# A change to a kernel

A Trainium2 kernel in Tile. Each change is traced through the code before it is run; then its result is given, and at the end why.

## The inputs

From the reference program:

~~~python
D_MODEL = 2048
BATCH = 1
SEQ = 256
DEPTH = 1
N_META = 16
N_HEADS = 16
HEAD_DIM = 128
D_ATTN = N_HEADS * HEAD_DIM
KV_RANK = 256
IDX_HEADS = 8
IDX_DIM = 64
TOPK_MAX = 256
POOL_WINDOWS = (2, 4, 8, 16)
N_POOL_GROUPS = 4
D_POOL = D_MODEL // 2
POOL_GROUP = D_POOL // N_POOL_GROUPS
D_FF = 4 * D_MODEL
Q_BLOCK = 128
EPS = 1e-6
SPLIT_SIZES = (D_ATTN, KV_RANK, IDX_HEADS * IDX_DIM, IDX_DIM, IDX_HEADS, D_POOL, D_MODEL, D_MODEL)
N_IN = sum(SPLIT_SIZES)
kernel_name = "hybrid_dsa_multiscale_pool_gated"
_drawn_inputs = setup_inputs
def setup_inputs(seed: int = 0) -> dict:
    key = jax.random.key(seed)
    ks = jax.random.split(key, 17)
    f32 = jnp.float32
    def nrm(k, shape, fan_in):
        return jax.random.normal(k, shape, f32) * (fan_in ** -0.5)
    def gain(k, shape):
        return 1.0 + 0.02 * jax.random.normal(k, shape, f32)
    return {
        "x": jax.random.normal(ks[0], (BATCH, SEQ, D_MODEL), f32),
        "meta_tokens": jax.random.normal(ks[1], (N_META, D_MODEL), f32),
        "norm_mix_g": gain(ks[2], (DEPTH, D_MODEL)),
        "w_in": nrm(ks[3], (DEPTH, D_MODEL, N_IN), D_MODEL),
        "kv_norm_g": gain(ks[4], (DEPTH, KV_RANK)),
        "idx_k_norm_g": gain(ks[5], (DEPTH, IDX_DIM)),
        "w_uk": nrm(ks[6], (DEPTH, N_HEADS, KV_RANK, HEAD_DIM), KV_RANK),
        "w_uv": nrm(ks[7], (DEPTH, N_HEADS, KV_RANK, HEAD_DIM), KV_RANK),
        "w_attn_o": nrm(ks[8], (DEPTH, D_ATTN, D_MODEL), D_ATTN),
        "w_pool": nrm(ks[9], (DEPTH, N_POOL_GROUPS, POOL_GROUP, POOL_GROUP), POOL_GROUP),
        "pool_scale": gain(ks[10], (DEPTH, D_POOL)),
        "w_pool_o": nrm(ks[11], (DEPTH, D_POOL, D_MODEL), D_POOL),
        "w_out": nrm(ks[12], (DEPTH, D_MODEL, D_MODEL), D_MODEL),
        "norm_mlp_g": gain(ks[13], (DEPTH, D_MODEL)),
        "w_mlp_in": nrm(ks[14], (DEPTH, D_MODEL, D_FF), D_MODEL),
        "w_mlp_out": nrm(ks[15], (DEPTH, D_FF, D_MODEL), D_FF),
        "final_norm_g": gain(ks[16], (D_MODEL,)),
    }
def setup_inputs(seed=0):
    import zlib
    import numpy as np
    out = dict(_drawn_inputs(seed))
    spreads = {}
    factors = {'norm_mix_g': 3.267,
     'kv_norm_g': 8.0,
     'idx_k_norm_g': 4.654,
     'pool_scale': 18.448,
     'norm_mlp_g': 10.769,
     'final_norm_g': 8.441}
    for name, (base, spread) in spreads.items():
        noise = np.random.default_rng([zlib.crc32(name.encode()), seed]).standard_normal(out[name].shape)
        drawn = base * np.exp(spread * noise) if base else spread * noise
        out[name] = __import__('jax').numpy.asarray(drawn.astype(out[name].dtype))
    for name, factor in factors.items():
        out[name] = (out[name] * factor).astype(out[name].dtype)
    return out
~~~

## The kernel

This version passes the check below. Parts that the changes do not touch are left out, as marked.

~~~python
# ... lines 1 to 4 stand in the diff
from concourse.masks import make_identity
from concourse._compat import with_exitstack
F32 = mybir.dt.float32
F32R = mybir.dt.float32r
AF = mybir.ActivationFunctionType
ALU = mybir.AluOpType
AX = mybir.AxisListType
PSUM = bass.MemoryType.PSUM
P = 128
D = 2048
KC = D // P
S = 256
NM = 16
L = S + NM
# ... lines 19 to 22 left out
IDIM = 64
TOPK = L // 4
# ... lines 25 to 27 left out
EPS = 1e-6
# ... lines 29 to 32 left out
C_KI = C_QI + IH * IDIM
C_P = C_KI + IDIM + IH
C_GA = C_P + NG * GRP
C_GB = C_GA + D
N0 = NM + P
N1 = L
SC = N0 + N1
NEG = -1.5e38
REPL = -3.0e38
BIG = 3.0e38
NSLOT = 40
NPLAIN = 18
RAW_BUFS = 3
# ... lines 46 to 54 stand in the diff
        self.low = min(self.low, len(self.free))
        return t
    def put(self, t):
        self.free.append(t)
def flat(slot):
    return slot.rearrange("p a b -> p (a b)")
@with_exitstack
def decoder_layer(ctx, tc, x, meta, g_mix, w_in, kv_g, ik_g, w_uk, w_uv, w_ao, w_pool,
                  pool_scale, w_po, w_out, g_mlp, w1, w2, g_fin, out):
    nc = tc.nc
    x, out, w_in, w_ao, w_po, w_out, w1, w2 = x[0], out[0], w_in[0], w_ao[0], w_po[0], w_out[0], w1[0], w2[0]
    w_uk, w_uv, w_pool = w_uk[0], w_uv[0], w_pool[0]
    act = ctx.enter_context(tc.tile_pool(name="act", bufs=1))
# ... lines 68 to 81 stand in the diff
    def mbank():
        return pm.tile([P, 512], F32, tag="m", name="m")
    def split_psum(dst, ps, n, rows=P):
        A.copy(dst[:rows, 0, :n], ps)
        V.tensor_tensor(out=dst[:rows, 1, :n], in0=ps, in1=dst.bitcast(F32)[:rows, 0, :n], op=ALU.subtract)
    def split_sbuf(dst, src, n):
        A.copy(dst[:, 0, :n], src)
        V.tensor_tensor(out=dst[:, 1, :n], in0=src, in1=dst.bitcast(F32)[:, 0, :n], op=ALU.subtract)
    def split_scaled(dst, ps, n, col):
        A.activation(dst[:, 0, :n], ps, AF.Copy, scale=col)
        V.scalar_tensor_tensor(out=dst[:, 1, :n], in0=ps, scalar=col, in1=dst.bitcast(F32)[:, 0, :n],
                               op0=ALU.mult, op1=ALU.subtract)
    def split_stages(dst, src, n):
        return [lambda: A.copy(dst[:, 0, :n], src),
                lambda: V.tensor_tensor(out=dst[:, 1, :n], in0=src, in1=dst.bitcast(F32)[:, 0, :n],
                                        op=ALU.subtract)]
    def pair(ps, dst=None):
        b = evp.tile([P, S], F32, tag="b", bufs=3, name="b")
        t = evp.tile([P, S], F32, tag="t", bufs=5, name="t") if dst is None else dst
        return t, [lambda: A.copy(b, ps[:, 1]),
                   lambda: V.tensor_tensor(out=t, in0=ps[:, 0], in1=b, op=ALU.add)]
    def split_pair(dst, ps):
        t, st = pair(ps)
        return st + split_stages(dst, t, S)
    def wave(jobs):
        for w in range(max(len(st) + j for j, st in enumerate(jobs))):
            for j, st in enumerate(jobs):
                if 0 <= w - j < len(st):
                    st[w - j]()
    def mm3(ps, wh, wl, xh, xl, first, last):
        T.matmul(ps, wh, xh, start=first, stop=False)
        T.matmul(ps, wh, xl, start=False, stop=False)
        T.matmul(ps, wl, xh, start=False, stop=last)
    ident = cst.tile([P, P], F32, name="ident")
    dup = cst.tile([IDIM, P], F32, name="dup")
    ones = cst.tile([P, P], F32, name="ones")
    V.memset(ones, 1.0)
    make_identity(nc, ident)
    xs = [[plain.get() for _ in range(4)] for _ in range(2)]
    ms = [plain.get() for _ in range(4)]
    def load_x(dst, s):
        for t in range(2):
            nc.sync.dma_start(out=flat(dst[t][s])[:, 0:512], in_=x[t * P:(t + 1) * P, s * 512:(s + 1) * 512])
    def gain_rows(g):
        return g.rearrange("o (c p) -> (o c) p", p=P)
    grow = cst.tile([KC, P], F32, name="grow")
    A.dma_start(out=grow, in_=gain_rows(g_mix))
    grow2 = cst.tile([27, P], F32, name="grow2")
    for s in range(4):
        G.dma_start(out=flat(ms[s])[0:NM, 0:512], in_=meta[:, s * 512:(s + 1) * 512])
    G.dma_start(out=grow2[0:16, :], in_=gain_rows(g_mlp))
    G.dma_start(out=grow2[16:24, :], in_=gain_rows(pool_scale))
    G.dma_start(out=grow2[24:26, :], in_=gain_rows(kv_g))
    G.dma_start(out=grow2[26:27, 0:IDIM], in_=ik_g)
    G.dma_start(out=grow2[26:27, IDIM:P], in_=ik_g)
    gcol = cst.tile([P, 43], F32, name="gcol")
    units = deque()
    loading = [None]
    blocks = []
    class Block:
# ... lines 142 to 147 stand in the diff
            blocks.append(Block(u, src, shape, mm, pops))
        return blocks[-len(halves)]
    def load_unit(part=None):
        if units:
            if not part:
                u = units.popleft()
                u["raw"] = wraw.tile([P, 2048], F32, tag="raw", name="raw")
                loading[0] = u
            u = loading[0]
            if part is None:
                u["load"](u["raw"])
            else:
                u["load"](u["raw"], (2 * part, 2 * part + 2))
# ... lines 161 to 168 left out
    def split_block(b, i):
# ... lines 170 to 178 left out
        else:
            hi = wsp.tile([P, 1024], F32R, tag="hi", name="hi")
            lo = wsp.tile([P, 1024], F32R, tag="lo", name="lo")
            hv = hi[:, 0:a * n].rearrange("p (a n) -> p a n", a=a)
            lv = lo[:, 0:a * n].rearrange("p (a n) -> p a n", a=a)
            if i == 0:
                for kk in range(a):
                    A.copy(hv[:, kk], src[:, kk])
                    V.tensor_tensor(out=lv[:, kk], in0=src[:, kk], in1=hv.bitcast(F32)[:, kk], op=ALU.subtract)
                b.hi, b.lo = hv, lv
                return
            A.copy(hv, src)
            if POOL_FROM <= i < POOL_TO and a == 2:
                for e, kk in ((G, 1), (V, 0)):
                    e.tensor_tensor(out=lv[:, kk], in0=src[:, kk], in1=hv.bitcast(F32)[:, kk], op=ALU.subtract)
# ... lines 194 to 199 stand in the diff
    pools = deque()
    gates = deque()
    pool_a, pool_b = [], []
    def pop_side():
        if pool_b:
            pool_b.pop()()
        if pool_a:
            pool_b.append(pool_a.pop()())
        if side:
            if side[0][1] is None or side[0][1]():
                side.popleft()[0]()
        elif pools:
            pool_a.append(pool_tile(pools.popleft()))
        elif gates and not pool_b:
            sigmoid(gates.popleft())
    def w_unit(w, k0, c0, ncol, mm, last=False):
        def load(raw, ks=(0, 4)):
            a, b = ks
            nc.sync.dma_start(out=raw[:, a * ncol:b * ncol].rearrange("p (k n) -> p k n", n=ncol),
                              in_=w[(k0 + a) * P:(k0 + b) * P, c0:c0 + ncol].rearrange("(k p) n -> p k n", p=P))
# ... lines 220 to 226 stand in the diff
            def go(hi, lo):
                if k == 0:
                    st["ps"] = [gbank() for _ in range(tiles)]
                wides = [wide is not None and wide[j] for j in range(tiles)]
                pss = [st["ps"][j][:, 0:L] if wides[j] else st["ps"][j].rearrange("p (a n) -> p a n", a=2)
                       for j in range(tiles)]
                todo = [(j, kk) for j in range(tiles) for kk in range(2)]
                if k == 0 and lead:
                    todo.sort(key=lambda jk: jk[1])
                for j, kk in todo:
                    ps = pss[j]
                    xt, o = rhs(k + kk)
                    wh, wl = hi[:, kk, j * P:(j + 1) * P], lo[:, kk, j * P:(j + 1) * P]
                    f, l = k + kk == 0, k + kk == nk - 1
                    if wides[j]:
                        mm3(ps, wh, wl, xt[:, 0, :], xt[:, 1, :], f, l)
                    else:
# ... lines 244 to 250 stand in the diff
            b = w_unit(w, 4 * u, c0, ncol, mm, u == nk // 4 - 1)
            first = first or b
        return first
    def slab_n(w, k_base, c0, lhs, nk, done):
        st = {}
        def mm(k):
            kb = k - k_base
            def go(hi, lo):
                if kb == 0:
                    st["ps"] = [gbank() for _ in range(2)]
                for t in range(2):
                    ps = st["ps"][t]
                    for kk in range(2):
                        xh, xl = lhs(kb + kk, t)
                        f, l = kb + kk == 0, kb + kk == nk - 1
                        T.matmul(ps, xh, hi[:, kk], start=f, stop=False)
                        T.matmul(ps, xh, lo[:, kk], start=False, stop=False)
                        T.matmul(ps, xl, hi[:, kk], start=False, stop=l)
                if kb + 2 == nk:
                    wave([done(t, st["ps"][t]) for t in range(2)])
            return go
        first = None
        for u in range(nk // 4):
            b = w_unit(w, k_base + 4 * u, c0, 512, mm, u == nk // 4 - 1)
            first = first or b
        return first
    def slab_last(w, k_base, c0, lhs, nk, done):
        kept = []
        def half_mm(ps, t, i, c=slice(0, 512)):
            hi, lo = ([w[:, c] for w in part] for part in kept[i])
            for kk in range(2):
                xh, xl = lhs(2 * i + kk, t)
# ... lines 283 to 286 left out
        ps = []
        def mm(k):
            i = (k - k_base) // 2
            def go(hi, lo):
                if i == 0:
                    ps.extend(gbank() for _ in range(3))
                kept.append((hi, lo) if isinstance(hi, list) else ([hi[:, 0], hi[:, 1]], [lo[:, 0], lo[:, 1]]))
                half_mm(ps[0], 0, i)
                if i == nk // 2 - 1:
                    done(0, [ps[0][:, 0:256], ps[0][:, 256:512]])
                    for h in range(2):
                        for n in range(nk // 2):
                            half_mm(ps[1 + h][:, 0:256], 1, n, slice(256 * h, 256 * h + 256))
                    done(1, [ps[1][:, 0:256], ps[2][:, 0:256]])
# ... lines 301 to 321 left out
    def push_kv_norm():
        env = {}
# ... lines 324 to 346 left out
        def s4():
            kvf = kvraw["t"]
            for cc in range(2):
                t = slots.get()
                split_sbuf(t, kvf[:, cc, :], L)
                ckv.append(t)
            for k in ("sq", "r"):
                plain.put(env[k])
            plain.put(kvraw["t"])
        for f in (s0, s1, s2, s2b, s2c, s3, s4):
            push(f)
    def done_a2(j, ps):
        if j < 2:
            t = slots.get()
            qi.append(t)
            return split_pair(t, ps)
        kw["raw"] = plain.get()
        push_index()
        return [lambda: A.copy(kw["raw"][:, 0, :], ps)]
    bias = cst.tile([P, SC], F32, name="bias")
    SEC = ((0, N0), (N0 + 4, N1))
    def push_index():
        env = {}
        def s1():
            raw = kw["raw"]
            ps = mbank()
            for t in range(2):
                T.transpose(ps[:, t * P:(t + 1) * P], raw[:, 0, NM + t * P:NM + (t + 1) * P], ident)
            for t in range(2):
                A.activation(wn[t], ps[:, t * P + IDIM:t * P + IDIM + IH], AF.Copy, scale=r_w[:, t:t + 1])
            V.tensor_tensor(out=raw[0:IDIM, 1, :], in0=raw[0:IDIM, 0, :], in1=rbc[0:IDIM], op=ALU.mult)
        def s1b():
            env["sq"] = plain.get()
            A.activation(env["sq"][0:IDIM, 0, :], kw["raw"][0:IDIM, 1, :], AF.Square)
        def s2():
            raw = kw["raw"]
# ... lines 383 to 407 left out
        def score(h):
            def go():
                rl = flat(env["rl"][h % 2])
                b = (h % 2) * IDIM
                q, k = qi[h // 2], kw["k"]
                ps = mbank()
                for t, c0, n in ((0, 0, N0), (1, N0, N1)):
                    qh = q[b:b + IDIM, 0, t * P:(t + 1) * P]
                    ql = q[b:b + IDIM, 1, t * P:(t + 1) * P]
                    mm3(ps[:, c0:c0 + n], qh, ql, k[b:b + IDIM, 0, 0:n], k[b:b + IDIM, 1, 0:n], True, True)
                for t, c0, n in ((0, 0, N0), (1, N0, N1)):
                    A.activation(rl[:, c0:c0 + n], ps[:, c0:c0 + n], AF.Relu, scale=r_i[:, t:t + 1])
                if h > 0:
                    acc(h - 1)
            return go
        def acc(h):
# ... lines 424 to 444 left out
        def rnd(r):
            last = (r + 1) * 8 > TOPK
            def go():
                work = flat(env["work"])
                for t in range(2):
                    w0, n = SEC[t]
                    V.max(env["m8"][t], work[:, w0:w0 + n])
                    if last:
                        V.memset(env["m8"][t][:, TOPK % 8:8], BIG)
                        n += 8 - TOPK % 8
                    V.match_replace(work[:, w0:w0 + n], env["m8"][t], work[:, w0:w0 + n], REPL)
# ... lines 456 to 477 left out
    def kv_block(m):
        def load(raw):
            for kind, w in ((0, w_uk), (1, w_uv)):
                nc.sync.dma_start(out=raw[:, kind * 512:(kind + 1) * 512].rearrange("p (a e) -> p a e", e=DH),
                                  in_=w[2 * m:2 * m + 2].rearrange("h (c p) e -> p (h c) e", p=P))
        def go(hi, lo):
            hi = hi.rearrange("p k (h c e) -> p k h c e", h=2, c=2)
            lo = lo.rearrange("p k (h c e) -> p k h c e", h=2, c=2)
# ... lines 486 to 506 left out
        at, pops = KV_AT, 0
# ... lines 508 to 511 left out
    def push_attention():
        env = {}
        def s1(h):
            def go():
# ... lines 516 to 524 left out
                st = stp.tile([P, 8], F32, tag="st", name="st")
# ... lines 526 to 532 left out
        def s1b(h):
            sm, st = env[h]
            f = flat(sm)
            for t, c0, n in ((0, 0, N0), (1, N0, N1)):
                A.activation(f[:, c0:c0 + n], f[:, c0:c0 + n], AF.Exp, bias=st[:, t:t + 1],
                             accum_out=st[:, 2 + t:3 + t])
        def s2(h):
            sm, st = env[h]
# ... lines 541 to 544 left out
        def s3(h):
            def go():
# ... lines 547 to 564 left out
        def s4(h):
            def go():
# ... lines 567 to 585 left out
        def both(f, g):
            def go():
                for h in (f, g):
                    if h is not None:
                        h()
# ... lines 591 to 597 left out
    def done_q(s):
        def go(j, ps):
            t = slots.get()
            def last():
                qT[4 * s + j] = t
            return split_pair(t, ps) + [last]
# ... lines 604 to 612 left out
    def done_ga(s):
        def go(j, ps):
            if j % 2 == 0:
                ga.append(plain.get())
            return scaled_pair(half(ga, 4 * s + j), ps)
# ... lines 618 to 625 left out
    def done_gb(s):
        def go(j, ps):
            if j % 2 == 0:
                bq.append(plain.get())
            b = half(bq, 4 * s + j)
            if s == 3 and j == 3:
                for k in range(KC):
                    slots.put(hT[k])
            if j % 2 == 0:
                return scaled_pair(b, ps)
            return scaled_pair(b, ps) + [lambda t=bq[-1]: gates.append(t)]
# ... lines 637 to 640 left out
    def done_p(s):
        def go(j, ps):
            i = 4 * s + j
            if i % 2 == 0:
                praw.append(plain.get())
            return [scaled(praw[i // 2][:, i % 2, :], ps, L), lambda: pools.append(i)]
        return go
    def pool_tile(i):
        g = i // 2
        p = praw[i // 2][:, i % 2, :]
        tmp = plain.get()
# ... lines 652 to 670 left out
    def pool_blocks():
        def load(raw):
            nc.sync.dma_start(out=raw.rearrange("p (a n) -> p a n", n=GRP),
                              in_=w_pool.rearrange("g (c p) n -> p (g c) n", p=P))
        def mm(hf):
            def go(hi, lo):
                for g in range(2):
                    gg = 2 * hf + g
                    for j in range(2):
                        ps = gbank()[:, 0:S]
                        for c in range(2):
                            y = yT[2 * gg + c]
                            mm3(ps, hi[:, 2 * g + c, j * P:(j + 1) * P], lo[:, 2 * g + c, j * P:(j + 1) * P],
                                y[:, 0, 0:S], y[:, 1, 0:S], c == 0, c == 1)
                        t = slots.get()
                        split_scaled(t, ps, S, gcol[:, 32 + 2 * gg + j:33 + 2 * gg + j])
                        bp.append(t)
                    for c in range(2):
                        slots.put(yT.pop(2 * gg + c))
# ... lines 690 to 692 left out
        add_unit(load, [(src(hf), (4, GRP), mm(hf), 0) for hf in range(2)])
# ... lines 694 to 696 left out
    def done_e(s):
        def go(j, ps):
            b = half(bq, 4 * s + j)
            if s == 3 and j == 3:
                for t in bp:
                    slots.put(t)
            t, st = pair(ps)
            return st + [lambda: V.tensor_tensor(out=b, in0=t, in1=b, op=ALU.mult)]
# ... lines 705 to 708 left out
    def done_d(s):
        def go(j, ps):
            i = 4 * s + j
            g, b = half(ga, i), half(bq, i)
            t = slots.get()
            a, st = pair(ps)
            def last():
                mg.append(t)
                if i % 2:
                    plain.put(ga[i // 2])
                    plain.put(bq[i // 2])
                if i == KC - 1:
                    for h in range(H):
                        slots.put(oT[h])
            return st + [lambda: V.tensor_tensor(out=a, in0=a, in1=g, op=ALU.mult),
                         lambda: V.tensor_tensor(out=a, in0=a, in1=b, op=ALU.add)] + split_stages(t, a, S) + [last]
        return go
    hr = [[None] * 4 for _ in range(2)]
    ss = cst.tile([P, 2, 5], F32, name="ss")
    V.memset(ss, 0.0)
# ... lines 729 to 735 stand in the diff
                G.dma_start(out=flat(hr[t][s])[:, 0:512], in_=x[t * P:(t + 1) * P, s * 512:(s + 1) * 512])
    def lhs_mg(k, t):
        return mg[k][:, 0, t * P:(t + 1) * P], mg[k][:, 1, t * P:(t + 1) * P]
    def square_piece(t, s):
# ... lines 740 to 748 stand in the diff
            def last():
                push(lambda: square_piece(t, s))
                if t == 1:
                    for c in range(4):
                        push(lambda c=c: h2_chunk(4 * s + c))
                    if s == 3:
                        push(norm2_stat)
                        for m in mg:
                            slots.put(m)
            return [lambda: V.tensor_tensor(out=f, in0=ps, in1=f, op=ALU.add), last]
        return go
    def h2_chunk(c):
        s, cc = c // 4, c % 4
        ps = mbank()
        for t in range(2):
            T.transpose(ps[:, t * P:(t + 1) * P], flat(hr[t][s])[:, cc * P:(cc + 1) * P], ident)
# ... lines 765 to 810 stand in the diff
            t = plain.get()
            G.dma_start(out=flat(t)[:, 0:512],
                        in_=g_fin[s * 512:(s + 1) * 512].partition_broadcast(P))
# ... lines 814 to 845 stand in the diff
    for s in range(3):
        slab_t(w_in, C_Q + s * 512, 4, rhs_h, done=done_q(s))
    for s in range(4):
        slab_t(w_in, C_GA + s * 512, 4, rhs_h, done=done_ga(s))
        if s == 1:
            slab_t(w_in, C_Q + 3 * 512, 4, rhs_h, done=done_q(3))
    for s in range(2):
        slab_t(w_in, C_P + s * 512, 4, rhs_h, done=done_p(s), wide=(1, 1, 1, 1))
    for s in range(4):
        slab_t(w_in, C_GB + s * 512, 4, rhs_h, done=done_gb(s))
    for m in range(H // 2):
        kv_block(m)
# ... lines 858 to 864 left out
    for s in range(4):
        b = slab_n(w_out, 0, s * 512, lhs_mg, KC, done_out(s))
        if s == 0:
            b.pre = reload_x
    for gi in range(4):
        n = len(blocks)
        mlp_group(gi)
        if gi == 3:
            blocks[n].pre = load_gf
    for b in blocks:
        if all(u is not b.unit for u in units):
            units.append(b.unit)
    rcol = cst.tile([P, 3], F32, name="rcol")
    r_q = cst.tile([P, 2], F32, name="r_q")
    r_i = cst.tile([P, 2], F32, name="r_i")
    r_w = cst.tile([P, 2], F32, name="r_w")
    rbc = cst.tile([P, L], F32, name="rbc")
    sm1 = cst.tile([P, 3, 4], F32, name="sm1")
    diag = cst.tile([P, 2, P], F32, name="diag")
    def gains2():
        ps = mbank()
        T.transpose(ps[:, 0:27], grow2, ident[0:27, 0:27])
        A.copy(gcol[:, 16:43], ps[:, 0:27])
    def stat(s, t, on_act):
        rows = NM if t == 2 else P
        src = flat(ms[s] if t == 2 else xs[t][s])[0:rows, 0:512]
        j = plain.get()
        if on_act:
            A.activation(flat(j)[0:rows, 0:512], src, AF.Square, accum_out=sm1[0:rows, t, s:s + 1])
        else:
            V.tensor_tensor_reduce(out=flat(j)[0:rows, 0:512], in0=src, in1=src, scale=1.0, scalar=0.0,
                                   op0=ALU.mult, op1=ALU.add, accum_out=sm1[0:rows, t, s:s + 1])
        plain.put(j)
    def norm1_stat():
        V.tensor_reduce(rcol, sm1, axis=AX.X, op=ALU.add)
# ... lines 900 to 910 left out
        for dst, c in ((r_q, DH), (r_i, IDIM), (r_w, IH)):
            V.tensor_scalar_mul(dst, rcol[:, 0:2], c ** -0.5)
    def norm1_rows():
        ps = mbank()
# ... lines 915 to 921 left out
        ps = mbank()
# ... lines 923 to 936 left out
    ps = mbank()
# ... lines 938 to 941 left out
    convert(0)
    for c in range(2, 4):
        chunk_in(c)
    convert(1)
    order = [(s, t) for s in range(4) for t in (0, 1)] + [(s, 2) for s in range(4)]
    for i in range(0, 12, 2):
        push(lambda i=i: (stat(*order[i], True), stat(*order[i + 1], i >= 8)))
    push(norm1_stat)
    push(gains2)
    push(norm1_recip)
    push(lambda: None)
    push(norm1_rows)
# ... lines 954 to 959 stand in the diff
            convert(i + 3)
        if i > 0:
            for _ in range(b.pops):
                pop_side()
        b.mm(b.hi, b.lo)
        if b.split_late:
            convert(i + 3)
        if i < 6:
            chunk_in(2 * i + 4)
            chunk_in(2 * i + 5)
            convert(i + 2)
_INS = ['x', 'meta_tokens', 'norm_mix_g', 'w_in', 'kv_norm_g', 'idx_k_norm_g', 'w_uk', 'w_uv', 'w_attn_o',
        'w_pool', 'pool_scale', 'w_pool_o', 'w_out', 'norm_mlp_g', 'w_mlp_in', 'w_mlp_out', 'final_norm_g']
_OUTS = [((1, 256, 2048), 'float32')]
def kernel(**inputs):
# ... lines 975 to 980 left out
    arrays, args = {}, []
    for name in _INS:
        a = _np.ascontiguousarray(inputs[name])
        arrays[f"in_{name}_dram"] = a
        args.append(nc.dram_tensor(f"in_{name}_dram", a.shape, _mybir.dt.from_np(a.dtype), kind="ExternalInput").ap())
    for i, (shape, dtype) in enumerate(_OUTS):
        dt = _mybir.dt.from_np(_np.dtype(dtype))
        args.append(nc.dram_tensor(f"out_{i}_dram", shape, dt, kind="ExternalOutput").ap())
# ... lines 989 to 992 left out
~~~

## The check

Each version is built for the chip and then run in the instruction-level simulator with its race detector on. The run must end, and the outputs must be finite and agree with the reference within bounds. A version can fail by a data race, a semaphore race, a deadlock, NaN or inf, wrong values, a read of memory that it has not written, or a refusal by the build. The simulator fills memory that was never written with NaN and refuses most reads of bytes that still belong to an earlier tile. Tile gives a tile its slot at its first write; tiles of one tag take their slots in the order in which the code first writes them, while other ready work may be reordered; a deadlock over slots is found when the kernel is built.

## Change 1, to the kernel above

~~~diff
--- before.py
+++ after.py
@@ -1,4 +1,5 @@
-from collections import deque
+from contextlib import ExitStack
+from collections import defaultdict, deque
 import concourse.bass as bass
 import concourse.tile as tile
 from concourse import mybir
@@ -46,9 +47,12 @@
 KV_AT = 51
 WARM = 9
 POOL_FROM, POOL_TO = 20, 112
+NWORK = 20
+SUMS = (1, 3, 5, 6)
+WALK = ((0, 1, 2, 3, 4, 5, 6, 7), (1, 0, 3, 2, 5, 4, 6, 7))
 class Slots:
-    def __init__(self, pool, n, dtype, name):
-        self.free = deque(pool.tile([P, 2, L], dtype, name=f"{name}{i}") for i in range(n))
+    def __init__(self, pool, n, dtype, name, w=L):
+        self.free = deque(pool.tile([P, 2, w], dtype, name=f"{name}{i}") for i in range(n))
         self.low = n
     def get(self):
         t = self.free.popleft()
@@ -68,14 +72,16 @@
     cst = ctx.enter_context(tc.tile_pool(name="cst", bufs=1))
     wraw = ctx.enter_context(tc.tile_pool(name="wraw", bufs=RAW_BUFS))
     wsp = ctx.enter_context(tc.tile_pool(name="wsp", bufs=4))
-    ptp = ctx.enter_context(tc.tile_pool(name="ptp", bufs=2))
     evp = ctx.enter_context(tc.tile_pool(name="evp", bufs=1))
     stp = ctx.enter_context(tc.tile_pool(name="stp", bufs=4))
+    early = ExitStack()
+    ptp = early.enter_context(tc.tile_pool(name="ptp", bufs=2))
+    fpl = early.enter_context(tc.tile_pool(name="fpl", bufs=1))
     pg = ctx.enter_context(tc.tile_pool(name="pg", bufs=5, space=PSUM))
     pm = ctx.enter_context(tc.tile_pool(name="pm", bufs=3, space=PSUM))
     ctx.enter_context(tc.manual_schedule())
     slots = Slots(act, NSLOT, F32R, "r")
-    plain = Slots(act, NPLAIN, F32, "f")
+    plain = Slots(fpl, NPLAIN, F32, "f")
     V, A, T, G = nc.vector, nc.scalar, nc.tensor, nc.gpsimd
     def gbank():
         return pg.tile([P, 512], F32, tag="g", name="g")
@@ -142,6 +148,7 @@
         def __init__(self, unit, src, shape, mm, pops=1, pre=None):
             self.unit, self.src, self.shape, self.mm, self.pops, self.pre = unit, src, shape, mm, pops, pre
             self.split_late = self.keep = False
+            self.sums = self.extra = None
     def add_unit(load, halves):
         u = {"load": load, "left": len(halves)}
         for src, shape, mm, pops in halves:
@@ -194,6 +201,8 @@
             else:
                 V.tensor_tensor(out=lv, in0=src, in1=hv.bitcast(F32), op=ALU.subtract)
             b.hi, b.lo = hv, lv
+            if b.extra is not None:
+                b.extra()
     side = deque()
     def push(fn, ready=None):
         side.append((fn, ready))
@@ -220,7 +229,7 @@
         def src(hf):
             return lambda raw: raw[:, 2 * hf * ncol:2 * (hf + 1) * ncol].rearrange("p (k n) -> p k n", k=2)
         return add_unit(load, [(src(hf), (2, ncol), mm(k0 + 2 * hf), 0 if last and hf else 1) for hf in range(2)])
-    def slab_t(w, c0, tiles, rhs, nk=KC, done=None, wide=None, lead=False):
+    def slab_t(w, c0, tiles, rhs, nk=KC, done=None, wide=None, lead=False, more=None):
         ncol = tiles * P
         st = {}
         def mm(k):
@@ -244,7 +253,8 @@
                         T.matmul(ps, wh, xt[:, :, o:o + S], start=f, stop=False)
                         T.matmul(ps[:, 0], wl, xt[:, 0, o:o + S], start=False, stop=l)
                 if k + 2 == nk:
-                    wave([done(j, pss[j]) for j in range(tiles)])
+                    jobs = [done(j, pss[j]) for j in range(tiles)]
+                    wave(jobs + (more() if more else []))
             return go
         first = None
         for u in range(nk // 4):
@@ -729,7 +739,12 @@
     ssum = cst.tile([P, 2], F32, name="ssum")
     rstd = cst.tile([P, 2], F32, name="rstd")
     h2 = [None] * KC
+    late = {}
     def reload_x():
+        nonlocal plain
+        early.close()
+        late["pool"] = ctx.enter_context(tc.tile_pool(name="late", bufs=1, reuse_waits="tile"))
+        plain = Slots(late["pool"], NWORK, F32, "w", S)
         for s in range(4):
             for t in range(2):
                 hr[t][s] = plain.get()
@@ -740,9 +755,10 @@
         j = plain.get()
         A.activation(flat(j)[:, 0:512], flat(hr[t][s])[:, 0:512], AF.Square, accum_out=ss[:, t, s:s + 1])
         plain.put(j)
-    def mean_sq(t=slice(0, 2)):
-        V.tensor_reduce(ssum[:, t], ss[:, t], axis=AX.X, op=ALU.add)
-        V.tensor_scalar(ssum[:, t], ssum[:, t], 1.0 / D, EPS, op0=ALU.mult, op1=ALU.add)
+    def mean_sq(t=slice(0, 2), dst=None):
+        dst = ssum if dst is None else dst
+        V.tensor_reduce(dst[:, t], ss[:, t], axis=AX.X, op=ALU.add)
+        V.tensor_scalar(dst[:, t], dst[:, t], 1.0 / D, EPS, op0=ALU.mult, op1=ALU.add)
     def done_out(s):
         def go(t, ps):
             f = flat(hr[t][s])[:, 0:512]
@@ -765,46 +781,245 @@
         h2[c] = slots.get()
         split_scaled(h2[c], ps[:, 0:S], S, gcol[:, 16 + c:17 + c])
     r2sq = cst.tile([P, 2], F32, name="r2sq")
+    msq = cst.tile([P, 2], F32, name="msq")
     def norm2_stat():
-        mean_sq()
-        V.reciprocal(r2sq, ssum)
+        mean_sq(dst=msq)
+        V.reciprocal(r2sq, msq)
+        for s in range(4):
+            for t in range(2):
+                push(lambda s=s, t=t: scale_up(t, s))
+    def scale_up(t, s):
+        r = hr[t][s]
+        c = ("12", "11", "22", "21")[2 * t + s % 2]
+        acc[s // 2, c] = r
+        A.activation(flat(r)[:, 0:512], flat(r)[:, 0:512], AF.Copy, scale=msq[:, t:t + 1])
     def rhs_h2(k):
         return h2[k], 0
+    hooks = defaultdict(list)
+    acc = {}
+    hc = hr
+    CROSS = {"11": (0, 1), "12": (0, 0), "21": (1, 1), "22": (1, 0)}
+    def at(i, fn, *args):
+        hooks[i].append(lambda: fn(*args))
+    def mm_n(ps, xh, xl, wh, wl, first, last):
+        T.matmul(ps, xh, wh, start=first, stop=False)
+        T.matmul(ps, xh, wl, start=False, stop=False)
+        T.matmul(ps, xl, wh, start=False, stop=last)
+    def sums_tile(tag):
+        return late["pool"].tile([P, 1024], F32, tag=tag, name=tag)
+    def mix_unit(k0, c0, summed, mms):
+        def load(raw):
+            nc.sync.dma_start(out=raw.rearrange("p (k n) -> p k n", n=1024),
+                              in_=w2[k0 * P:(k0 + 2) * P, c0:c0 + 1024].rearrange("(k p) n -> p k n", p=P))
+        def two(v):
+            return v.rearrange("p (k n) -> p k n", k=2)
+        if not summed:
+            add_unit(load, [(lambda raw, kk=kk: two(raw[:, kk * 1024:(kk + 1) * 1024]), (2, 512), mms[kk], 0)
+                            for kk in range(2)])
+            return
+        tt = {}
+        add_unit(load, [(lambda raw: two(tt["a"]), (2, 512), mms[0], 0),
+                        (lambda raw: two(tt["b"]), (2, 512), mms[1], 0),
+                        (lambda raw: two(raw[:, 512:1536]), (2, 512), mms[2], 0)])
+        ba, bb, bc = blocks[-3:]
+        def sums_a():
+            raw = ba.unit["raw"]
+            tt["a"] = sums_tile("ta")
+            V.tensor_tensor(out=two(tt["a"]), in0=two(raw[:, 512:1536]),
+                            in1=raw[:, 0:512].unsqueeze(1).to_broadcast([P, 2, 512]), op=ALU.add)
+        def sums_b():
+            raw = ba.unit["raw"]
+            tt["b"] = sums_tile("tb")
+            V.tensor_tensor(out=tt["b"][:, 0:512], in0=tt["a"][:, 0:512], in1=raw[:, 1024:1536], op=ALU.add)
+            V.tensor_tensor(out=tt["b"][:, 512:1024], in0=tt["b"][:, 0:512], in1=raw[:, 1536:2048], op=ALU.add)
+        def extra():
+            raw = bc.unit["raw"]
+            bc.hi2 = late["pool"].tile([P, 512], F32R, tag="xh", name="xh")
+            bc.lo2 = late["pool"].tile([P, 512], F32R, tag="xl", name="xl")
+            A.copy(bc.hi2, raw[:, 1536:2048])
+            V.tensor_tensor(out=bc.lo2, in0=raw[:, 1536:2048], in1=bc.hi2.bitcast(F32), op=ALU.subtract)
+        ba.sums, bb.sums, bc.extra = sums_a, sums_b, extra
+        mms[3].append(bc)
+    def mix_group(gi, n, hid, comb, bank):
+        walk = WALK[n]
+        final = (gi, n) in ((2, 1), (3, 0))
+        f = len(blocks)
+        last_s = max(x for x in range(8) if walk[x] in SUMS)
+        first_s = min(x for x in range(8) if walk[x] in SUMS)
+        starts = []
+        def part(c, t, i):
+            return hid[c][:, i, t * P:(t + 1) * P]
+        def a(c, t):
+            return part(c, t, 0), part(c, t, 1)
+        def c_mm(p, kk, x):
+            def go(hi, lo):
+                for c in ("22", "21", "12", "11"):
+                    t, h = CROSS[c]
+                    mm_n(bank[c], *a(2 * p + kk, t), hi[:, h], lo[:, h], kk == 0 and x == 0, x == 7 and kk == 1)
+            return go
+        def s_mm(p, x):
+            own = []
+            ka, kb = 2 * p, 2 * p + 1
+            fr, la = x == first_s, x == last_s
+            def cb(i):
+                v = comb[p][i // 2]
+                return v[:, 0, (i % 2) * P:(i % 2 + 1) * P], v[:, 1, (i % 2) * P:(i % 2 + 1) * P]
+            def go_a(hi, lo):
+                mm_n(bank["5"], *cb(1), hi[:, 0], lo[:, 0], fr, la)
+                mm_n(bank["7"], *cb(0), hi[:, 1], lo[:, 1], fr, la)
+            def go_b(hi, lo):
+                mm_n(bank["6"], *cb(2), hi[:, 0], lo[:, 0], fr, la)
+                mm_n(bank["21"], *a(kb, 1), hi[:, 1], lo[:, 1], x == 0, False)
+            def go_c(hi, lo):
+                mm_n(bank["1"], *a(ka, 0), hi[:, 0], lo[:, 0], fr, la)
+                mm_n(bank["12"], *cb(3), hi[:, 1], lo[:, 1], x == 0, False)
+                mm_n(bank["11"], *a(kb, 0), own[0].hi2, own[0].lo2, x == 0, False)
+            return [go_a, go_b, go_c, own]
+        for x, p in enumerate(walk):
+            starts.append(len(blocks))
+            if p in SUMS:
+                mix_unit(gi * KC + 2 * p, n * 1024, True, s_mm(p, x))
+            else:
+                mix_unit(gi * KC + 2 * p, n * 1024, False, [c_mm(p, kk, x) for kk in range(2)])
+        e = len(blocks)
+        def drain(c):
+            first = gi == 0 and c not in CROSS
+            r = plain.get()
+            if first:
+                acc[n, c] = r
+            A.copy(flat(r)[:, 0:512], bank[c])
+            if not first:
+                d = flat(acc[n, c])[:, 0:512]
+                G.dma_start(out=d, in_=flat(r)[:, 0:512], accum_op=ALU.add)
+                plain.put(r)
+        if n == 0:
+            def get_c():
+                bank["22"] = gbank()
+                for c in ("21", "12", "11"):
+                    bank[c] = mbank()
+            def get_p():
+                for c in ("5", "7", "6", "1"):
+                    bank[c] = gbank()
+            at(f - 3, get_c)
+            at(f, get_p)
+        ls = starts[last_s]
+        if not final:
+            for i, c in ((ls + 2, "5"), (ls + 2, "7"), (ls + 3, "6"), (ls + 4, "1"), (e, "22"), (e, "21"),
+                         (e, "12"), (e, "11")):
+                at(i, drain, c)
+        else:
+            env = {}
+            def tmp(k):
+                env[k] = plain.get()
+                return flat(env[k])[:, 0:512]
+            def add(dst, ps, o, op=ALU.add):
+                V.tensor_tensor(out=dst, in0=ps, in1=o, op=op)
+            def v(k):
+                return flat(env[k])[:, 0:512]
+            def f1():
+                A.copy(tmp("p1"), bank["1"])
+                add(tmp("u"), bank["6"], v("p1"), ALU.subtract)
+                add(tmp("q"), bank["7"], v("u"))
+            def f2():
+                add(v("u"), bank["5"], v("u"))
+                add(tmp("w"), bank["5"], v("q"))
+                for c, k in (("22", "w"), ("21", "q"), ("12", "u"), ("11", "p1")):
+                    d = flat(acc[n, c])[:, 0:512]
+                    add(d, d, v(k), ALU.subtract if c == "21" else ALU.add)
+                    plain.put(env.pop(k))
+            def out(c):
+                t, h = CROSS[c]
+                d = flat(acc[n, c])[:, 0:512]
+                add(d, bank[c], d)
+                if gi == 3:
+                    push(lambda: final_pre(t, 2 * n + h))
+            at(ls + 3, f1)
+            at(ls + 4, f2)
+            for c in ("22", "21", "12", "11"):
+                at(e, out, c)
+    def join(n):
+        def v(c):
+            return flat(acc[n, c])[:, 0:512]
+        for d, c, op in (("6", "1", ALU.subtract), ("7", "6", ALU.add), ("6", "5", ALU.add), ("5", "7", ALU.add),
+                         ("12", "6", ALU.add), ("21", "7", ALU.subtract), ("22", "5", ALU.add), ("11", "1", ALU.add)):
+            push(lambda d=d, c=c, op=op: V.tensor_tensor(out=v(d), in0=v(d), in1=v(c), op=op))
+        def done():
+            for c in ("6", "7", "5", "1"):
+                plain.put(acc.pop((n, c)))
+        push(done)
     def mlp_group(gi):
         hid = []
+        comb = {}
+        us = {}
         def done_1(s):
-            def go(j, ps):
+            sp = [p for p in (2 * s, 2 * s + 1) if p in SUMS]
+            def stages(j, ps):
+                c = 4 * s + j
                 t = slots.get()
                 hid.append(t)
-                u, st = pair(ps)
+                dst = None
+                if c // 2 in sp:
+                    if c % 2 == 0:
+                        us[c // 2] = late["pool"].tile([P, 512], F32, tag="us", name="us")
+                    dst = us[c // 2][:, (c % 2) * S:(c % 2 + 1) * S]
+                u, st = pair(ps, dst)
                 def last():
                     if gi == 3 and len(hid) == KC and j == 3:
                         for c in range(KC):
                             slots.put(h2[c])
                 return st + [lambda: V.scalar_tensor_tensor(out=u, in0=u, scalar=0.0, in1=u, op0=ALU.max,
                                                             op1=ALU.mult)] + split_stages(t, u, S) + [last]
-            return go
+            def combs(p):
+                u = us[p]
+                cs = late["pool"].tile([P, 512], F32, tag="cs", name="cs")
+                comb[p] = [slots.get(), slots.get()]
+                u4 = u.rearrange("p (a n) -> p a n", n=P)
+                c4 = cs.rearrange("p (a n) -> p a n", n=P)
+                tt = V.tensor_tensor
+                return [lambda: None, lambda: None,
+                        lambda: tt(out=c4[:, 0:2], in0=u4[:, 1:2].to_broadcast([P, 2, P]), in1=u4[:, 0:4:3],
+                                   op=ALU.subtract),
+                        lambda: tt(out=c4[:, 2], in0=u4[:, 0], in1=c4[:, 1], op=ALU.subtract),
+                        lambda: tt(out=c4[:, 3], in0=u4[:, 2], in1=c4[:, 2], op=ALU.subtract)] + \
+                    split_stages(comb[p][0], cs[:, 0:S], S) + split_stages(comb[p][1], cs[:, S:2 * S], S)
+            def go(j, ps):
+                if j < 3:
+                    return stages(j, ps)
+                st = stages(j, ps)
+                return st
+            return go, sp, combs
         def lhs_hid(k, t):
             return hid[k][:, 0, t * P:(t + 1) * P], hid[k][:, 1, t * P:(t + 1) * P]
         def done_2(s):
             def go(t, ps):
-                f = flat(hr[t][s])[:, 0:512]
-                def last():
-                    if s == 3 and t == 1:
-                        for m in hid:
-                            slots.put(m)
-                    if gi == 3:
-                        push(lambda: final_pre(t, s))
-                return [lambda: V.scalar_tensor_tensor(out=f, in0=ps, scalar=r2sq[:, t:t + 1], in1=f,
-                                                       op0=ALU.mult, op1=ALU.add), last]
+                f = flat(hc[t][s])[:, 0:512]
+                return [lambda: V.tensor_tensor(out=f, in0=ps, in1=f, op=ALU.add),
+                        lambda: push(lambda: final_pre(t, s))]
             return go
+        if gi in (2, 3):
+            at(len(blocks) + 3, join, 3 - gi)
         for s in range(4):
-            slab_t(w1, gi * D + s * 512, 4, rhs_h2, done=done_1(s))
-        for s in range(4):
-            if gi < 3 or s < 3:
-                slab_n(w2, gi * KC, s * 512, lhs_hid, KC, done_2(s))
-            else:
-                slab_last(w2, gi * KC, s * 512, lhs_hid, KC, final)
+            done, sp, combs = done_1(s)
+            slab_t(w1, gi * D + s * 512, 4, rhs_h2, done=done, more=lambda sp=sp, combs=combs: [combs(p) for p in sp])
+        bank = {}
+        mix_group(gi, 0, hid, comb, bank)
+        if gi < 3:
+            mix_group(gi, 1, hid, comb, bank)
+            def free():
+                for m in hid:
+                    slots.put(m)
+                for v in comb.values():
+                    for m in v:
+                        slots.put(m)
+            at(len(blocks), free)
+        else:
+            def free():
+                for v in comb.values():
+                    for m in v:
+                        slots.put(m)
+            at(len(blocks), free)
+            slab_n(w2, gi * KC, 1024, lhs_hid, KC, done_2(2))
+            slab_last(w2, gi * KC, 1536, lhs_hid, KC, final)
     gf = []
     def load_gf():
         for s in range(4):
@@ -814,32 +1029,36 @@
             gf.append(t)
         A.activation(rstd, ssum, AF.Sqrt)
     def final_pre(t, s):
-        square_piece(t, s)
-        f = flat(hr[t][s])[:, 0:512]
-        V.tensor_tensor(out=f, in0=f, in1=flat(gf[s])[:, 0:512], op=ALU.mult)
+        f = flat(hc[t][s])[:, 0:512]
+        j = plain.get()
+        A.activation(flat(j)[:, 0:512], f, AF.Square, scale=r2sq[:, t:t + 1], accum_out=ss[:, t, s:s + 1])
+        plain.put(j)
+        V.scalar_tensor_tensor(out=f, in0=f, scalar=r2sq[:, t:t + 1], in1=flat(gf[s])[:, 0:512],
+                               op0=ALU.mult, op1=ALU.mult)
     def final(t, ps):
-        f = flat(hr[t][3])
+        f = flat(hc[t][3])
         o = plain.get()
         j = plain.get()
         g = flat(gf[3])
         cols = (slice(0, 256), slice(256, 512))
         for i, c in enumerate(cols):
-            V.scalar_tensor_tensor(out=f[:, c], in0=ps[i], scalar=r2sq[:, t:t + 1], in1=f[:, c],
-                                   op0=ALU.mult, op1=ALU.add)
-            A.activation(flat(j)[:, c], f[:, c], AF.Square, accum_out=ss[:, t, 3 + i:4 + i])
-        V.tensor_tensor(out=flat(o)[:, cols[0]], in0=f[:, cols[0]], in1=g[:, cols[0]], op=ALU.mult)
+            V.tensor_tensor(out=f[:, c], in0=ps[i], in1=f[:, c], op=ALU.add)
+            A.activation(flat(j)[:, c], f[:, c], AF.Square, scale=r2sq[:, t:t + 1], accum_out=ss[:, t, 3 + i:4 + i])
+        V.scalar_tensor_tensor(out=flat(o)[:, cols[0]], in0=f[:, cols[0]], scalar=r2sq[:, t:t + 1],
+                               in1=g[:, cols[0]], op0=ALU.mult, op1=ALU.mult)
         mean_sq(slice(t, t + 1))
         A.activation(rstd[:, t:t + 1], ssum[:, t:t + 1], AF.Sqrt)
-        V.tensor_tensor(out=flat(o)[:, cols[1]], in0=f[:, cols[1]], in1=g[:, cols[1]], op=ALU.mult)
+        V.scalar_tensor_tensor(out=flat(o)[:, cols[1]], in0=f[:, cols[1]], scalar=r2sq[:, t:t + 1],
+                               in1=g[:, cols[1]], op0=ALU.mult, op1=ALU.mult)
         V.reciprocal(rstd[:, t:t + 1], rstd[:, t:t + 1])
         for s in range(4):
-            f = flat(o if s == 3 else hr[t][s])[:, 0:512]
+            f = flat(o if s == 3 else hc[t][s])[:, 0:512]
             if s == 1:
                 A.activation(f, f, AF.Copy, scale=rstd[:, t:t + 1])
             else:
                 V.tensor_scalar_mul(f, f, rstd[:, t:t + 1])
         for s in range(4):
-            f = flat(o if s == 3 else hr[t][s])[:, 0:512]
+            f = flat(o if s == 3 else hc[t][s])[:, 0:512]
             nc.sync.dma_start(out=out[t * P:(t + 1) * P, s * 512:(s + 1) * 512], in_=f)
     slab_t(w_in, C_KV, 4, rhs_h, done=done_a1, wide=(1, 1, 0, 0), lead=True)
     slab_t(w_in, C_QI + 256, 3, rhs_h, done=done_a2, wide=(0, 0, 1))
@@ -954,6 +1173,10 @@
     for i, b in enumerate(blocks):
         if b.pre is not None:
             b.pre()
+        for fn in hooks.pop(i, ()):
+            fn()
+        if i + 4 < len(blocks) and blocks[i + 4].sums is not None:
+            blocks[i + 4].sums()
         if i == 6:
             convert(8)
         if i >= 6 and not b.split_late:
~~~

### Trace

1. The diff, in order.
   - Imports: `ExitStack` and `defaultdict` are added.
   - Constants: `NWORK`, `SUMS` and `WALK` are new. `Slots` takes a width `w`.
   - Pools: `ptp` and `fpl` (the 18 plain tiles) move under `early`, which can be closed.
   - `Block` gains `sums` and `extra`. `split_block` calls `extra`. `slab_t` takes `more`.
   - `reload_x` closes `early` and opens pool `late` with 20 tiles `[P, 2, 256]`.
   - `mean_sq` takes `dst`. `norm2_stat` writes `msq` and pushes eight `scale_up` calls.
   - New: `mix_unit`, `mix_group`, `join`, and tags `ta`, `tb`, `xh`, `xl`, `us`, `cs`. All eight PSUM banks (5 of `g`, 3 of `m`) are used.
   - `mlp_group`, `final_pre` and `final` are rewritten. The main loop runs `hooks` and `sums`.

2. Space after `early.close()`, bytes per partition.
   - `act` is 40 × 2176 = 87040, `wraw` 24576, `wsp` 4 × 8192 = 32768, `evp` 8192. Together 152576.
   - `late`: 20 × 2048 = 40960, `ta` and `tb` 8192, `xh`, `xl`, `us`, `cs` 8192. Together 57344, so 209920.
   - Printed `cst` tiles: five of 512, `gcol` 172, `bias` 1664, `rbc` 1088, `diag` 1024, which is 6508. The sum is 216428 plus small tiles.
   - The Trainium skill's SBUF page gives 224 KiB less a 16 KiB descriptor scratch, 212992. The sum is about 3.4 KiB above that. The full 224 KiB is 229376, so the result depends on how much scratch is reserved. Lines 975 to 980, around the construction of `nc`, are left out. A refusal is a real possibility, though not established.

3. Plain slots in `late`. Eight go to `hr`. In group 0, `drain` keeps 4 for n = 0 and 4 for n = 1, so 16, and later drains take one temporary each. Group 2 pushes `join(1)`, which frees 4 before its final n = 1. Group 3 loads 4 `gf` tiles: 8 + 4 + 4 = 16, plus temporaries, within 20. The deque does not run empty.

4. Old plain tiles. Does anything use an `fpl` tile after the close? `done_d` returns `ga` and `bq` by the last merge tile, before the first `w_out` block whose `pre` is `reload_x`. Later `plain.get()` calls see the rebound name through `nonlocal plain`. No printed user remains.

5. PSUM slots. `get_c` at f − 3 takes one `g` and three `m` tiles. The slab still in flight holds four `g` tiles, so five in all. `get_p` at f takes four `g` tiles, after the slab's `wave` has read the old ones. In group 0 the `m` users are `h2_chunk` calls; the four w1 slabs give 28 pops before the mix, more than the items pushed. At e, hooks drain `22`, `21`, `12`, `11` ahead of `b.mm`. No cycle shows.

6. Scaling. `scale_up` multiplies the residual by `msq`, and the final `r2sq` = 1/`msq` gives h + y/msq, since h2 carries no rstd and the hidden value is squared. Keys: t = 0, even s gives "12", matching `CROSS["12"] = (0, 0)`; t = 1, even s gives "22", matching (1, 0). This closes.

7. Operands of the sums. `raw[:, 0:512].unsqueeze(1).to_broadcast([P, 2, 512])` is an SBUF read with a repeated element, all from partition 0. `u4[:, 0:4:3]` picks pieces 0 and 3. Both are legal along the free dimension. The accumulating DMA is issued from GpSimd, which is the side that supports it, and Tile orders it against the other accesses of `acc`.

8. Accumulation, n = 0. `WALK[0]` starts with p = 0, not in `SUMS`, so x = 0 is `c_mm`. With kk = 0 the flag `kk == 0 and x == 0` is true for "22", "21", "12" and "11": four starts. The sum banks start at `fr`, first_s = 1. "5" and "7" start in `go_a`, "6" in `go_b`, "1" in `go_c`. At x = 7, p = 7, kk = 1 gives stop. All eight banks are correct.

9. Accumulation, n = 1. `WALK[1]` = (1, 0, 3, 2, 5, 4, 6, 7). At x = 0, p = 1 is in `SUMS`, so `s_mm` runs.
   - `go_b` has `mm_n(bank["21"], ..., x == 0, False)`: start.
   - `go_c` has the same flag for "12" and "11": start.
   - `s_mm` never touches bank "22".
   At x = 1, p = 0 runs `c_mm`. For "22" the flag is `kk == 0 and x == 0`, which is false because x = 1. The later `c_mm` trips, x = 3, 5, 7, are false too. Does anything else start "22" for n = 1?

10. Following it. `if n == 0:` guards `get_c`, so n = 1 keeps the same `bank["22"]` tile. Its n = 0 drain, `A.copy(flat(r)[:, 0:512], bank[c])`, only reads. The skill's PSUM page says that a matmul without the first flag adds where the written bit is set, that the stop flag leaves the bits set, and that ScalarE and VectorE do not change them. The n = 0 matmuls set the bits of all 512 columns. So on the chip n = 1's "22" result is its own product plus the entire n = 0 "22" sum.

11. Reach of the fault. Groups 0, 1 and 2 each run `mix_group(gi, 1, ...)` on such a bank. Groups 0 and 1 drain it into `acc[1, "22"]`, and group 2 adds it in `out`. That is token tile t = 1, columns 1024 to 1535. The extra term has the size of the MLP contribution itself. Row scaling in `final` then spreads the error to all columns of rows 128 to 255. The bytes are written and belong to the live tile, so no NaN or stale-owner refusal arises, and Tile orders the drain before the new writes.

12. Remaining places. `slab_last` and `done_2(2)` cover group 3's columns 1024 to 2047 with the ordinary three products, and `hc` is `hr`. The combination tiles for p = 1, 3, 5, 6 are made in the slab holding those chunks, after `us` is filled, because the `combs` jobs come last in `wave` with two empty stages in front. Each `ta` is written by `sums_a` and read by `sums_b` one block later. The load distance for `raw` lies in left-out lines.

13. Weighing. The missing start on bank "22" for n = 1 holds on every schedule. The space total is an earlier obstacle, and it hinges on an unseen scratch setting. The forecast is a completed build and run with values that disagree with the reference, with a space refusal as second choice.

Verdict before the run: it gives wrong values (chance of passing: 3 in 100).

### Result

The version was refused by the build.

~~~text
ValueError: Not enough space for pool "late" with 56 kb per partition, max_allocated=0 in MemoryType.SB. There was 51.84375 kb per partition left
  Pool allocated at kernel.py:746
  line 1213, in kernel: decoder_layer(tc, *args)
~~~

## Trying a fix

Step 2: `late` asks 56 kb, 57344 bytes, against 51.84375 kb left; three work tiles fewer give 50 kb. Steps 9 and 10: "22" lacks a start. Also mended: `load_gf` reads unwritten `ssum`; in walk 0, p = 6 rewrites one-buffer `xh`, `xl` before p = 5's `go_c`.

~~~diff
--- before.py
+++ after.py
@@ -48,5 +48,5 @@
 WARM = 9
 POOL_FROM, POOL_TO = 20, 112
-NWORK = 20
+NWORK = 17
 SUMS = (1, 3, 5, 6)
 WALK = ((0, 1, 2, 3, 4, 5, 6, 7), (1, 0, 3, 2, 5, 4, 6, 7))
@@ -840,4 +840,5 @@
             V.tensor_tensor(out=bc.lo2, in0=raw[:, 1536:2048], in1=bc.hi2.bitcast(F32), op=ALU.subtract)
         ba.sums, bb.sums, bc.extra = sums_a, sums_b, extra
+        bc.split_late = True
         mms[3].append(bc)
     def mix_group(gi, n, hid, comb, bank):
@@ -847,4 +848,5 @@
         last_s = max(x for x in range(8) if walk[x] in SUMS)
         first_s = min(x for x in range(8) if walk[x] in SUMS)
+        first_c = min(x for x in range(8) if walk[x] not in SUMS)
         starts = []
         def part(c, t, i):
@@ -856,5 +858,6 @@
                 for c in ("22", "21", "12", "11"):
                     t, h = CROSS[c]
-                    mm_n(bank[c], *a(2 * p + kk, t), hi[:, h], lo[:, h], kk == 0 and x == 0, x == 7 and kk == 1)
+                    mm_n(bank[c], *a(2 * p + kk, t), hi[:, h], lo[:, h],
+                         kk == 0 and x == (first_c if c == "22" else 0), x == 7 and kk == 1)
             return go
         def s_mm(p, x):
@@ -1028,5 +1031,5 @@
                         in_=g_fin[s * 512:(s + 1) * 512].partition_broadcast(P))
             gf.append(t)
-        A.activation(rstd, ssum, AF.Sqrt)
+        A.activation(rstd, msq, AF.Sqrt)
     def final_pre(t, s):
         f = flat(hc[t][s])[:, 0:512]
~~~

Seventeen work tiles make `late` 50 kb. The count peaks at 16 held plus one drain temporary in groups 0 and 1, and at 16 in the final mixes, so the deque should not run empty. Bank "22" now starts at its first plain pair, `msq` is written before `load_gf`, and `xh` is read before its rewrite. Left-out load and split lines and the reuse of the closed pool remain the risks. Chance of passing: 66 in 100.

The patched version passed the check.

The run confirms that the patched version builds and passes; it was not run on a chip. The patch cures the fault: `late` now fits. With 17 tiles and 16 held, each drain waits for the previous temporary, an overlap given up. 18 tiles less one `evp` buffer `t` would fit, left-out users permitting. The rewrite of one-buffer `xh`, `xl` was no fault to mend: the code writes the new tiles before p = 5's `go_c`, but Tile makes that write wait for the last use of the old ones. No run tested `split_late`, the `msq` read or the "22" start alone.

## Why change 1 failed

The deciding rule is the message's: a pool must fit in the space left when it opens. Before the change the plain tiles lived in `act` for the whole kernel, and no pool was opened halfway, so one layout served every phase. Closing `early` gives back only its own pools; `cst`, `evp` and the weight pools stay open beneath `late`.

On a chip. The build refuses this version, so no program exists and nothing reaches a chip.

The trace in hindsight. Step 2 added the right numbers and then left them open: "the result depends on how much scratch is reserved". Its 216428 bytes already exceeded the 212992 that the Trainium skill's SBUF page gives as usable on trn2, with `stp` and the small tiles still uncounted. The message agrees: 152576 for the four large pools plus 53088 left makes 205664, so a limit of about 212,800 leaves about 7,200 for constants and small tiles, close to the printed ones, while 229376 would need 23712. Step 13 then ranked a run-time fault above a refusal that comes before any run.

Step 6 said "This closes" without visiting `A.activation(rstd, ssum, AF.Sqrt)` in `load_gf`. With `mean_sq(dst=msq)`, nothing printed writes `ssum` before that read; the next printed writer is `final`. The patched version reads `msq`.

To carry over. When a change opens a new pool after closing others, add every pool still open, small tiles included, against the about 208 KiB usable per partition of trn2, and treat an excess as a refusal ahead of any run-time fault. When a helper's destination becomes a parameter, recheck every reader of the old destination.
